# A change to a kernel

A Trainium2 kernel in Tile for eight cores. Each change is traced through the code before it is run; then its result is given, and at the end why.

## The inputs

From the reference program:

~~~python
D_MODEL = 1024
BATCH = 1
SEQ = 1024
DEPTH = 1
CHUNK = 64
Q_BLOCK = 128
N_DIFF_HEADS = 4
DIFF_HEAD_DIM = 64
ATTN_WIDTH = N_DIFF_HEADS * 2 * DIFF_HEAD_DIM
SSM_WIDTH = D_MODEL - ATTN_WIDTH
SSM_GROUP_CH = 16
SSM_GROUPS = SSM_WIDTH // SSM_GROUP_CH
SSM_STATE = 64
MIX_WIDTH = ATTN_WIDTH + SSM_WIDTH
IN_PROJ_WIDTH = 3 * ATTN_WIDTH + SSM_WIDTH
N_EXPERT_GROUPS = 4
EXPERTS_PER_GROUP = 8
N_EXPERTS = N_EXPERT_GROUPS * EXPERTS_PER_GROUP
INNER_TOP_K = 2
D_EXPERT = D_MODEL // 2
MOE_BLOCK = 128
LN_EPS = 1e-5
RMS_EPS = 1e-5
kernel_name = "hymba_style_diffattn_s5_hiermoe_deepnorm"
~~~

The reference program's inputs, by name, type and shape, before any split over the cores:

~~~text
x: bfloat16 [1, 1024, 1024]
w_in: bfloat16 [1, 1024, 2048]
lam_q1: bfloat16 [1, 64]
lam_k1: bfloat16 [1, 64]
lam_q2: bfloat16 [1, 64]
lam_k2: bfloat16 [1, 64]
subln_g: bfloat16 [1, 128]
ssm_a_re: bfloat16 [1, 32, 64]
ssm_a_im: bfloat16 [1, 32, 64]
ssm_log_dt: bfloat16 [1, 32]
ssm_b_re: bfloat16 [1, 32, 64, 16]
ssm_b_im: bfloat16 [1, 32, 64, 16]
ssm_c_re: bfloat16 [1, 32, 16, 64]
ssm_c_im: bfloat16 [1, 32, 16, 64]
ssm_d: bfloat16 [1, 32, 16]
w_glu: bfloat16 [1, 512, 512]
b_glu: bfloat16 [1, 512]
w_out: bfloat16 [1, 1024, 1024]
ln1_g: bfloat16 [1, 1024]
ln1_b: bfloat16 [1, 1024]
w_router_group: bfloat16 [1, 1024, 4]
w_router_expert: bfloat16 [1, 1024, 32]
w_exp_gate: bfloat16 [1, 32, 1024, 512]
w_exp_up: bfloat16 [1, 32, 1024, 512]
w_exp_down: bfloat16 [1, 32, 512, 1024]
ln2_g: bfloat16 [1, 1024]
ln2_b: bfloat16 [1, 1024]
~~~

## The kernel

This version passes the check below. Parts that the changes do not touch are left out, as marked.

~~~python
import math
from contextlib import ExitStack
import concourse.bass as bass
from concourse import masks, mybir
from concourse.kernels.custom_comms.operand import get_peer_info
from concourse.libnrt import PhysicalAddress, logical_to_physical_core_id
BF = mybir.dt.bfloat16
F32 = mybir.dt.float32
U32 = mybir.dt.uint32
AF = mybir.ActivationFunctionType
ALU = mybir.AluOpType
AX = mybir.AxisListType
# ... lines 13 to 18 stand in the diff
I32 = mybir.dt.int32
def input_shard_spec():
    g = (None, C8)
    return {
        "ssm_a_re": g + (None,),
        "ssm_a_im": g + (None,),
        "ssm_log_dt": g,
        "ssm_b_re": g + (None, None),
        "ssm_b_im": g + (None, None),
        "ssm_c_re": g + (None, None),
        "ssm_c_im": g + (None, None),
        "ssm_d": g + (None,),
    }
def kernel(tc, ins, outs):
    nc = tc.nc
    out = outs[0]
    pid = nc.partition_id()
    with ExitStack() as top:
        E = top.enter_context
        E(nc.allow_non_contiguous_dma(reason="small parameter loads"))
        E(nc.allow_low_precision(reason="bf16 operands"))
        const = E(tc.sbuf_pool(name="const", bufs=1))
        wexp = E(tc.sbuf_pool(name="wexp", bufs=1))
        pst = ExitStack()
        psA = pst.enter_context(tc.psum_pool(name="psA", bufs=2))
        psB = pst.enter_context(tc.psum_pool(name="psB", bufs=4))
        def pA():
            return psA.tile([128, 1024], F32, name="pa", tag="pa")
        def pB(shape=(128, 512), dt=F32):
            return psB.tile(list(shape), dt, name="pb", tag="pb")
        V = nc.vector
        G = nc.gpsimd
        S = nc.scalar
        _n = [0]
        pool_ = [None]
        def st(shape, dt=F32):
            _n[0] += 1
            return pool_[0].tile(list(shape), dt, name=f"sp{_n[0]}")
        def tt(o, a, b, op, eng=V):
            eng.tensor_tensor(out=o, in0=a, in1=b, op=op)
        def ts(o, a, s1, op0, s2=None, op1=None, eng=V):
            if op1 is None:
                eng.tensor_scalar(out=o, in0=a, scalar1=s1, scalar2=None, op0=op0)
            else:
                eng.tensor_scalar(out=o, in0=a, scalar1=s1, scalar2=s2, op0=op0, op1=op1)
        wout = const.tile([128, 8, 1024], BF, name="wout")
        wglu = const.tile([128, 4, 512], BF, name="wglu")
        bglu = const.tile([128, 4], BF, name="bglu")
        wrt = const.tile([128, 8, 36], BF, name="wrt")
        subg = const.tile([128, 1], BF, name="subg")
        x_own = const.tile([128, 1024], BF, name="x_own")
# ... lines 70 to 76 stand in the diff
        hd = nc.dram_tensor("hd", [1024, 1024], BF)
        yd = nc.dram_tensor("yd", [1024, 1024], BF)
        early = ExitStack()
        ep = early.enter_context(tc.sbuf_pool(name="early", bufs=1))
        xstk = ExitStack()
        xp = xstk.enter_context(tc.sbuf_pool(name="xp", bufs=1))
        x_sb = [xp.tile([128, 1024], BF, name=f"x{t}") for t in range(8)]
        xv = ins["x"][0].rearrange("(t p) d -> t p d", p=128)
        wqk = ep.tile([128, 8, 128], BF, name="wqk")
        wv = ep.tile([128, 8, 128], BF, name="wv")
        wu = ep.tile([128, 8, 64], BF, name="wu")
        win = ins["w_in"][0].rearrange("(k p) n -> p k n", p=128)
        are = ep.tile([128, 2], BF, name="are")
        aim = ep.tile([128, 2], BF, name="aim")
        ldt = ep.tile([128, 2], BF, name="ldt")
# ... lines 92 to 96 left out
        for g2 in range(2):
            nc.sync.dma_start(out=ldt[64 * g2:64 * g2 + 64, :],
                              in_=ins["ssm_log_dt"][:, g2::2].to_broadcast([64, 2]))
# ... lines 100 to 107 left out
        ident = const.tile([128, 128], BF, name="ident")
        masks.make_identity(nc, ident[:])
        for t in range(1, 8):
            G.dma_start(out=x_sb[t][:], in_=xv[t])
        nc.scalar.dma_start(out=wu[:], in_=win[:, :, bass.ds(pid * 64 + 1536, 64)])
        nc.scalar.dma_start(out=wqk[:, :, 0:64], in_=win[:, :, bass.ds(pid * 64, 64)])
        nc.scalar.dma_start(out=wqk[:, :, 64:128], in_=win[:, :, bass.ds(pid * 64 + 512, 64)])
        nc.sync.dma_start(out=wv[:], in_=win[:, :, bass.ds((pid >> 1) * 128 + 1024, 128)])
        nc.sync.dma_start(out=wglu[:], in_=ins["w_glu"][0].rearrange("(q a) n -> q a n", a=4))
        nc.sync.dma_start(out=bglu[:], in_=ins["b_glu"][0].rearrange("(q a) -> q a", a=4))
        for i, n in enumerate(("lam_q1", "lam_k1", "lam_q2", "lam_k2")):
            nc.sync.dma_start(out=lamv[:, i], in_=ins[n][0:1, :].to_broadcast([128, 64]))
# ... lines 120 to 122 left out
        nc.sync.dma_start(out=x_own[:], in_=ins["x"][0, bass.ds(pid * 128, 128), :])
        nc.sync.dma_start(out=wout[:, 0:4], in_=ins["w_out"][0, 0:512].rearrange("(h d) n -> d h n", d=128))
        nc.sync.dma_start(out=wout[:, 4:8], in_=ins["w_out"][0, 512:1024].rearrange("(q a) n -> q a n", a=4))
        zero = const.tile([128, 256], BF, name="zero")
        nc.vector.memset(zero[:], 0.0)
        hist = []
        def bounded(i_):
# ... lines 130 to 134 left out
            hist.append(i_)
        for e in range(4):
            for dst, nm, kk in ((Gw, "w_exp_gate", 8), (Uw, "w_exp_up", 8), (Dw, "w_exp_down", 4)):
                src = ins[nm][0, bass.ds(pid + 8 * e, 1)].rearrange("o (k p) f -> p (o k) f", p=128)
                for hf in range(2):
                    ks = slice(hf * kk // 2, (hf + 1) * kk // 2)
                    bounded(nc.sync.dma_start(out=dst[:, e, ks], in_=src[:, ks]))
            if e == 1:
                for t in range(8):
                    bounded(nc.sync.dma_start(out=yd[t * 128:t * 128 + 128].rearrange("p (a b) -> p a b", a=4), in_=zero[:].unsqueeze(1).to_broadcast([128, 4, 256])))
            if e == 0:
                for i, n in enumerate(("ln1_g", "ln1_b")):
                    bounded(nc.sync.dma_start(out=lnb[:, i], in_=ins[n][0:1, :].to_broadcast([128, 1024])))
                for i, n in enumerate(("ln2_g", "ln2_b")):
                    for c in range(2):
                        nc.sync.dma_start(out=lnb2[c * 64:c * 64 + 64, i], in_=ins[n][0:1, c * 512:c * 512 + 512].to_broadcast([64, 512]))
        mrow = const.tile([1, 128], BF, name="mrow")
        G.memset(mrow[:, 0:64], 1.0)
        G.memset(mrow[:, 64:128], 0.0)
        mneg = const.tile([1, 128], BF, name="mneg")
        G.memset(mneg[:, 0:64], 0.0)
# ... lines 156 to 161 stand in the diff
        V.tensor_copy(pairm[:, 64:128], pairm[:, 0:64])
        nhalf = const.tile([128, 4], F32, name="nhalf")
        G.memset(nhalf[:], -0.5)
        triu = const.tile([128, 128], BF, name="triu")
        masks.make_upper_triangular(nc, triu[:], 1.0, diag=False)
        ones = const.tile([128, 128], BF, name="ones")
        G.memset(ones[:], 1.0)
        info = const.tile([128, 8, 4, 4], BF, name="info")
        G.iota(info[:, :, :, 0], pattern=[[128, 8], [0, 4]], base=0, channel_multiplier=0,
               allow_small_or_imprecise_dtypes=True)
        G.iota(info[:, :, :, 1], pattern=[[0, 8], [0, 4]], base=0, channel_multiplier=1,
               allow_small_or_imprecise_dtypes=True)
        G.memset(info[:, :, :, 2], 1.0)
        thr = const.tile([128, 4, 7], F32, name="thr")
        G.iota(thr[:], pattern=[[0, 4], [128, 7]], base=128, channel_multiplier=0, allow_small_or_imprecise_dtypes=True)
# ... lines 177 to 179 left out
        G.memset(qT[64:128, :], 0.0)
        G.memset(kT[64:128, :], 0.0)
        G.memset(kT[64:65, :], 1.0)
        vA = ep.tile([128, 8, 129], BF, name="vA")
        G.memset(vA[:, :, 128:129], 1.0)
# ... lines 185 to 187 left out
        m4 = st([64, 4], BF)
        G.memset(m4[:], 1.0)
        G.affine_select(out=m4[:], in_=m4[:], pattern=[[-16, 4]], compare_op=ALU.is_ge, fill=0.0, base=0, channel_multiplier=1)
        G.affine_select(out=m4[:], in_=m4[:], pattern=[[16, 4]], compare_op=ALU.is_ge, fill=0.0, base=15, channel_multiplier=-1)
        ABx = st([128, 2, 2, 9, 64], BF)
        CAx = st([128, 2, 2, 8, 64], BF)
        G.memset(ABx[:], 0.0)
        G.memset(CAx[:], 0.0)
        def xtr(t):
            tp = pB((128, 8, 128), BF)
            for k in range(8):
                nc.tensor.transpose(tp[:, k], x_sb[t][:, k * 128:(k + 1) * 128], ident[:])
            tcs = slice(t * 128, (t + 1) * 128)
            V.tensor_copy(xT[:, 0:4, tcs], tp[:, 0:4])
            S.copy(xT[:, 4:8, tcs], tp[:, 4:8])
        def proj_u(n):
            cs = slice(n * 512, (n + 1) * 512)
            u_ps = pB((64, 512))
            for k in range(8):
                nc.tensor.matmul(u_ps[:], lhsT=wu[:, k], rhs=xT[:, k, cs], start=(k == 0), stop=(k == 7))
            upv = u_ps[:].rearrange("p (c a q) -> p q a c", a=4, q=2)
            S.copy(u2[0:64, :, n * 64:(n + 1) * 64], upv[:, 1])
            V.tensor_copy(u2[64:128, :, n * 64:(n + 1) * 64], upv[:, 0])
        def proj_qk(n):
            cs = slice(n * 512, (n + 1) * 512)
            q_ps = pB()
            for k in range(8):
                nc.tensor.matmul(q_ps[:], lhsT=wqk[:, k], rhs=xT[:, k, cs], start=(k == 0), stop=(k == 7))
            S.copy(qT[0:64, cs], q_ps[0:64])
            S.copy(kT[0:64, cs], q_ps[64:128])
        def proj_v(t4):
# ... lines 219 to 224 left out
            S.copy(vA[:, t4 * 4:t4 * 4 + 4, 0:128], v_ps[:])
        def row_max(qb):
            nk = (qb + 1) * 128
            qs = slice(qb * 128, qb * 128 + 128)
# ... lines 229 to 235 left out
            V.tensor_reduce(out=nma[:, qb:qb + 1], in_=s1[:, 0:nk], axis=AX.X, op=ALU.max, negate=True)
        def max_row(t4):
            rw = pB((1, 512))
            for q4 in range(4):
                nc.tensor.matmul(rw[:, q4 * 128:q4 * 128 + 128], lhsT=nma[:, 4 * t4 + q4:4 * t4 + q4 + 1], rhs=ident[:],
                                 start=True, stop=True)
            S.copy(qT[64:65, t4 * 512:t4 * 512 + 512], rw[:])
        def scores(qb):
            nk = (qb + 1) * 128
            qs = slice(qb * 128, qb * 128 + 128)
# ... lines 246 to 251 left out
            S.activation(PT[:, 0:nk], s2_[:, 0:nk], AF.Exp, scale=0.125)
            return PT
        def values(qb, PT):
# ... lines 255 to 257 left out
            rs = ep2.tile([128, 1], F32, name="rs")
            V.reciprocal(rs[:], ops[:, 128:129])
            S.mul(o_all[:, qb], ops[:, 0:128], rs[:, 0:1])
        ET = mybir.EngineType
        msched = ExitStack()
        msched.enter_context(tc.manual_schedule(engines={ET.PE, ET.DVE, ET.Activation}))
        for t in range(4):
            xtr(t)
        dt_ = st([128, 2])
        S.activation(dt_[:], ldt[:], AF.Exp)
        er = st([128, 2])
        tt(er[:], are[:], dt_[:], ALU.mult)
        ei = st([128, 2])
        tt(ei[:], aim[:], dt_[:], ALU.mult)
        th = st([128, 2])
        S.activation(th[:], er[:], AF.Tanh, scale=0.5)
        mag = st([128, 4])
        S.activation(mag[:, 0:2], er[:], AF.Exp)
        S.activation(mag[:, 2:4], er[:], AF.Exp, scale=8.0)
        tn = st([128, 8])
        ts(tn[:, 0:2], ei[:], 1.0 / TWO_PI, ALU.mult)
        ts(tn[:, 2:4], ei[:], 1.0 / TWO_PI, ALU.mult, 0.25, ALU.add)
        ts(tn[:, 4:6], ei[:], 0.5 / TWO_PI, ALU.mult)
        ts(tn[:, 6:8], ei[:], 8.0 / TWO_PI, ALU.mult)
        tr = st([128, 8])
        ts(tr[:], tn[:], MAGIC, ALU.add, MAGIC, ALU.subtract)
        tf = st([128, 8])
        tt(tf[:], tn[:], tr[:], ALU.subtract)
        ang = ep.tile([128, 2, 2, 128], F32, name="ang")
        for gp in range(2):
            ts(ang[:, 0, gp], iota[:], tf[:, 6 + gp:7 + gp], ALU.mult)
            ts(ang[:, 1, gp], iota[:], tf[:, 6 + gp:7 + gp], ALU.mult, 0.25, ALU.add)
        angr = st([128, 2, 2, 128])
        ts(angr[:], ang[:], MAGIC, ALU.add, MAGIC, ALU.subtract)
        tt(ang[:], ang[:], angr[:], ALU.subtract)
        sc = st([128, 6])
        SINS = TWO_PI * (1.0 - 2.0e-7)
        S.activation(sc[:], tf[:, 0:6], AF.Sin, scale=SINS)
        EsEc = ang
        S.activation(EsEc[:], ang[:], AF.Sin, scale=SINS)
        sin1, cos1, sinh_ = sc[:, 0:2], sc[:, 2:4], sc[:, 4:6]
        pw = st([128, 2, 2, 9])
# ... lines 300 to 303 left out
        om = st([128, 2])
        ts(om[:], th[:], -1.0, ALU.mult, 1.0, ALU.add)
        V.reciprocal(om[:], om[:])
        em1 = st([128, 2])
        tt(em1[:], om[:], th[:], ALU.mult)
        ts(em1[:], em1[:], 2.0, ALU.mult)
        nr = st([128, 2])
        tt(nr[:], em1[:], cos1, ALU.mult)
        s2 = st([128, 2])
        tt(s2[:], sinh_, sinh_, ALU.mult)
        ts(s2[:], s2[:], 2.0, ALU.mult)
        tt(nr[:], nr[:], s2[:], ALU.subtract)
        ni = pw[:, 1, :, 1]
        den = st([128, 2])
        t0 = st([128, 2])
# ... lines 319 to 321 left out
        V.reciprocal(den[:], den[:])
# ... lines 323 to 381 left out
        def expand(X, x0, l0, src, neg_im, eng):
            prr = pw[:, 0, :, l0:l0 + 8].unsqueeze(3).to_broadcast(eshp)
            pri = pw[:, 1, :, l0:l0 + 8].unsqueeze(3).to_broadcast(eshp)
            prc = pwn[:, :, l0:l0 + 8].unsqueeze(3).to_broadcast(eshp) if neg_im else prr
            br_, bi_ = (src[:, ri].unsqueeze(2).to_broadcast(eshp) for ri in range(2))
# ... lines 387 to 391 left out
            for g2 in range(2):
                pr = slice(64 * g2, 64 * g2 + 64)
                for gp in range(2):
                    o = 16 * (2 * gp + g2)
                    for ri, l_, r_, op in ((0, a, b, ALU.subtract), (1, c, d, ALU.subtract if neg_im else ALU.add)):
                        if neg_im:
                            xo = X[pr, ri, gp, x0:x0 + 8].rearrange("p l (c b) -> p l b c", c=4)[:, :, o // 4:o // 4 + 4]
                            l_v, r_v = (v_[pr, gp].rearrange("p l (b c) -> p l b c", c=4) for v_ in (l_, r_))
                        else:
                            xo, l_v, r_v = X[pr, ri, gp, x0:x0 + 8, o:o + 16], l_[pr, gp], r_[pr, gp]
                        tt(xo, l_v, r_v, op, eng)
        expand(ABx, 1, 0, Bb, False, V)
        expand(CAx, 0, 1, Cc, True, G)
        xstk.close()
        sp = early.enter_context(tc.sbuf_pool(name="mid", bufs=1, reuse_waits="tile"))
        pool_[0] = sp
        ep2 = early.enter_context(tc.sbuf_pool(name="mid2", bufs=2, reuse_waits="tile"))
# ... lines 409 to 411 left out
        def pair(X, ri, gp, i):
            return X[:, ri, gp, i:i + 2].rearrange("p l c -> p (l c)")
        WBT = st([128, 2, 2, 4, 128], BF)
        for ri in range(2):
            for gp in range(2):
                wps = pB((128, 4, 128), BF)
                for m in range(4):
                    nc.tensor.transpose(wps[:, m], pair(ABx, ri, gp, 7 - 2 * m), ident[:])
                S.copy(WBT[:, ri, gp], wps[:])
# ... lines 421 to 435 left out
        tt(gin[:, 1], tc2[:], td[:], ALU.subtract)
# ... lines 437 to 440 left out
        gsc = st([128, 2, 2, 128])
        for ri in range(2):
            for gp in range(2):
                V.tensor_tensor_scan(out=gsc[:, ri, gp], data0=mag[:, 2 + gp:3 + gp].to_broadcast([128, 128]),
                                     data1=gin[:, ri, gp], initial=0.0, op0=ALU.mult, op1=ALU.add)
        Hp = st([128, 2, 2, 128], BF)
        G.memset(Hp[:, :, :, 0:1], 0.0)
        tt(ta[:], gsc[:, 0], ec, ALU.mult)
        tt(tb[:], gsc[:, 1], es, ALU.mult)
        tt(Hp[:, 0, :, 1:128], ta[:, :, 0:127], tb[:, :, 0:127], ALU.subtract)
# ... lines 451 to 462 left out
        idsw = st([128, 2, 64], BF)
        S.copy(idsw[:, 0].rearrange("p (c b) -> p c b", c=4), ident[:, 64:128].rearrange("p (b c) -> p c b", c=4))
        S.copy(idsw[:, 1].rearrange("p (c b) -> p c b", c=4), ident[:, 0:64].rearrange("p (b c) -> p c b", c=4))
        KT = st([128, 4, 128], BF)
        S.copy(KT[:, 1:4], kps[:, 1:4].rearrange("p d y c -> p d (y c)"))
        V.scalar_tensor_tensor(out=KT[:, 0], in0=idsw[:].rearrange("p y c -> p (y c)"), scalar=dcol[:, 0:1],
                               in1=kps[:, 0].rearrange("p y c -> p (y c)"), op0=ALU.mult, op1=ALU.add)
        z_r = const.tile([128, 2, 4, 64], BF, name="z_r")
        o_r = const.tile([128, 8, 128], BF, name="o_r")
        with tc.collective(replica_groups=RG, shared_outs=[z_r[:], o_r[:]], sems=2) as cc:
            s1_, s0 = cc.sems
# ... lines 474 to 476 left out
            pts.append(scores(2))
# ... lines 478 to 487 left out
            pts.append(scores(3))
# ... lines 489 to 494 left out
            S.activation(sq[:], yps[:], AF.Square)
            ts(sq[:], sq[:], 0.044715, ALU.mult, 1.0, ALU.add)
            tt(sq[:], sq[:], yps[:], ALU.mult)
            S.activation(sq[:], sq[:], AF.Tanh, scale=math.sqrt(2.0 / math.pi))
            V.scalar_tensor_tensor(out=zv, in0=sq[:], scalar=1.0, in1=yps[:], op0=ALU.add, op1=ALU.mult)
            i1 = cc.remote_dma_broadcast_einops(z_r[:].rearrange("p q c m -> p (q c m)"),
                                                zT[:].rearrange("p s k a -> p (s k a)"), remote_sem=s1_,
                                                rearrange="R (q c b) (S m) -> S (R b) (q c m)",
                                                sizes={"q": 2, "c": 4, "S": 8})
            for qb in range(3, 8):
                if qb < 7:
                    pts.append(scores(qb + 1))
                values(qb, pts[qb])
            lp = const.tile([128, 2, 64], F32, name="lp")
            ls = const.tile([128, 2], F32, name="ls")
            tt(lp[:], lamv[:, 0::2, :], lamv[:, 1::2, :], ALU.mult)
            V.tensor_reduce(out=ls[:], in_=lp[:], axis=AX.X, op=ALU.add)
            le = const.tile([128, 2], F32, name="le")
            S.activation(le[:], ls[:], AF.Exp)
            nlam = const.tile([128, 1], F32, name="nlam")
            tt(nlam[:], le[:, 1:2], le[:, 0:1], ALU.subtract)
            ts(nlam[:], nlam[:], -LAM_INIT, ALU.add)
            sg4 = const.tile([128, 1], F32, name="sg4")
            ts(sg4[:], subg[:], 4.0 * (1.0 - LAM_INIT), ALU.mult)
            hbglu = const.tile([128, 4], F32, name="hbglu")
            ts(hbglu[:], bglu[:], 0.5, ALU.mult)
            i0 = cc.remote_dma_broadcast_einops(o_r[:], o_all[:], remote_sem=s0, rearrange="R p S f -> S p R f")
            cc.wait_inc(s1_, i1, acquire=[z_r[:]])
            cc.wait_inc(s0, i0, acquire=[o_r[:]])
        msched.close()
        zr = z_r[:].rearrange("p q c (k a) -> p c k a q", a=4)
        sT = const.tile([128, 4, 16, 4, 2], BF, name="sT")
        for a2 in range(4):
# ... lines 528 to 530 left out
            t_g = const.tile([128, 16, 4, 2], BF, name=f"t_g{a2 % 2}", tag=f"t_g{a2 % 2}")
            S.activation(t_g[:], gps[:], AF.Tanh, scale=0.25, bias=hbglu[:, a2:a2 + 1])
            V.scalar_tensor_tensor(out=sT[:, a2], in0=t_g[:], scalar=1.0, in1=zr[:, a2], op0=ALU.add, op1=ALU.mult)
        early.close()
        pst.close()
        psL = E(tc.psum_pool(name="psL", bufs=8, reuse_waits="tile"))
        def pL(shape=(128, 512), dt=F32):
            return psL.tile(list(shape), dt, name="pl", tag="pl")
        def warm(n):
            wt = pL()
            for _ in range(n):
                nc.tensor.matmul(wt[:], lhsT=ident[:], rhs=wout[:, 0, 0:512], start=True, stop=True)
        late = ExitStack()
        lt = late.enter_context(tc.sbuf_pool(name="late", bufs=1, reuse_waits="tile"))
# ... lines 545 to 623 stand in the diff
            gpen = lt.tile([128, 4], F32, name="gpen")
            ts(gpen[:], iota[:, 0:4], gif[:, 0:1], ALU.not_equal, -1e30, ALU.mult)
            elm = lt.tile([128, 4, 8], F32, name="elm")
            tt(elm[:], lps[:, 4:36].rearrange("p (g e) -> p g e", g=4), gpen[:].unsqueeze(2).to_broadcast([128, 4, 8]), ALU.add)
# ... lines 628 to 722 stand in the diff
            ye = lt2.tile([128, 1024], BF, name="ye")
            for n in range(2):
                cs = slice(n * 512, n * 512 + 512)
                yp = pL()
                for hb in range(4):
                    nc.tensor.matmul(yp[:], lhsT=hid[:, hb], rhs=wsel(Dw, hb, cs), start=(hb == 0), stop=(hb == 3))
                if n == 0:
                    S.mul(ye[:, cs], yp[:], slc[:, 3:4])
                else:
                    ts(ye[:, cs], yp[:], slc[:, 3:4], ALU.mult)
            G.indirect_dma_start(out=yd[:], out_offset=bass.IndirectOffsetOnAxis(ap=isx[:, 0:1], axis=0), in_=ye[:],
# ... lines 734 to 753 stand in the diff
                rm8 = lt.tile([128, 8], F32, name="rm8")
                V.max(out=rm8[:], in_=rem[:])
                ri8 = lt.tile([128, 8], U32, name="ri8")
                V.max_index(out=ri8[:], in_max=rm8[:], in_values=rem[:])
                rif = lt.tile([128, 1], F32, name="rif")
                V.tensor_copy(rif[:], ri8[:, 0:1])
                rii = lt.tile([128, 1], I32, name="rii")
                V.tensor_copy(rii[:], rif[:])
                sel = lt.tile([128, 4], F32, name="sel")
                ts(sel[:], iota[:, 0:4], rif[:, 0:1], ALU.is_equal)
                step = lt.tile([128, 4], F32, name="step")
                ts(step[:], sel[:], -128.0, ALU.mult)
                tt(pos4[:], pos4[:], step[:].unsqueeze(1).to_broadcast([128, 8, 4]), ALU.add)
                tt(rem[:, 0:4], rem[:, 0:4], step[:], ALU.add)
# ... lines 768 to 774 stand in the diff
                wx = lt.tile([128, 8], F32, name="wx")
                V.tensor_reduce(out=wx[:], in_=wsl[:], axis=AX.X, op=ALU.add)
                infx = lt.tile([128, 8, 4], BF, name="infx")
# ... lines 778 to 785 stand in the diff
                wx_ = lambda W_, k, c: W_[:, bass.ds(ereg, 1), k, c].rearrange("p o f -> p (o f)")
                down(wx_, gate_up(wx_, xe), isx, slc)
# ... lines 788 to 808 stand in the diff
                sp = pL((128, 2))
                nc.tensor.matmul(sp[:], lhsT=pairm[:], rhs=mv[:], start=True, stop=True)
                ms = lt.tile([128, 2], F32, name=f"ms{h}")
                V.tensor_copy(ms[:], sp[:])
                vr = lt.tile([128, 1], F32, name=f"vr{h}")
                V.scalar_tensor_tensor(out=vr[:], in0=ms[:, 0:1], scalar=ms[:, 0:1], in1=ms[:, 1:2], op0=ALU.mult, op1=ALU.subtract)
# ... lines 815 to 840 stand in the diff
~~~

## The check

Each version is built for the chip and then run in the instruction-level simulator with its race detector on. The run must end, and the outputs must be finite and agree with the reference within bounds. A version can fail by a data race, a semaphore race, a deadlock, NaN or inf, wrong values, a read of memory that it has not written, or a refusal by the build. The simulator fills memory that was never written with NaN and refuses most reads of bytes that still belong to an earlier tile. Tile gives a tile its slot at its first write; tiles of one tag take their slots in the order in which the code first writes them, while other ready work may be reordered; a deadlock over slots is found when the kernel is built.

## Change 1, to the kernel above

~~~diff
--- before.py
+++ after.py
@@ -13,6 +13,8 @@
 RG = [list(range(8))]
 C8 = ("core_a", "core_b", "hbm")
 ALPHA = 2.0 ** 0.25
+ALPHA_HI = 1.1875
+ALPHA_LO = ALPHA - ALPHA_HI
 LAM_INIT = 0.8 - 0.6 * math.exp(0.0)
 MAGIC = 12582912.0
 TWO_PI = 2.0 * math.pi
@@ -70,7 +72,6 @@
         lamv = const.tile([128, 4, 64], BF, name="lamv")
         lnb = const.tile([128, 2, 1024], BF, name="lnb")
         lnb2 = const.tile([128, 2, 512], BF, name="lnb2")
-        hres = const.tile([128, 2, 512], BF, name="hres")
         Gw = wexp.tile([128, 4, 8, 512], BF, name="Gw")
         Uw = wexp.tile([128, 4, 8, 512], BF, name="Uw")
         Dw = wexp.tile([128, 4, 4, 1024], BF, name="Dw")
@@ -156,6 +157,14 @@
         G.memset(mneg[:, 64:128], -30000.0)
         iota = const.tile([128, 128], F32, name="iota")
         G.iota(iota[:], pattern=[[1, 128]], base=0, channel_multiplier=0, allow_small_or_imprecise_dtypes=True)
+        ares = const.tile([128, 2, 128], BF, name="ares")
+        rsel = const.tile([128, 2, 2, 192], BF, name="rsel")
+        G.memset(rsel[:], 0.0)
+        for i, c_ in enumerate((ALPHA_HI, ALPHA_LO)):
+            S.mul(ares[:, i], ident[:], 4.0 * c_)
+            S.mul(rsel[:, :, i, 64:128], ident[:].rearrange("p (h m) -> p h m", h=2), c_)
+        iota8 = const.tile([128, 128, 8], BF, name="iota8")
+        G.iota(iota8[:], pattern=[[1, 128], [0, 8]], base=0, channel_multiplier=0, allow_small_or_imprecise_dtypes=True)
         pairm = const.tile([128, 128], F32, name="pairm")
         tt(pairm[:, 0:64], ident[:, 0:64], ident[:, 64:128], ALU.add)
         ts(pairm[:, 0:64], pairm[:, 0:64], 0.5, ALU.mult)
@@ -545,79 +554,88 @@
         hbf = lt.tile([128, 1024], BF, name="hbf")
         stg = ExitStack()
         lt = stg.enter_context(tc.sbuf_pool(name="stg1", bufs=1, reuse_waits="tile"))
+        msched = ExitStack()
+        msched.enter_context(tc.manual_schedule(engines={ET.PE, ET.DVE, ET.Activation}))
+        mix = [pL() for _ in range(2)]
+        for n in range(2):
+            cs = slice(n * 512, n * 512 + 512)
+            for i in range(2):
+                nc.tensor.matmul(mix[n][:], lhsT=ares[:, i], rhs=x_own[:, cs], start=(i == 0), stop=False)
+            for i in range(4, 8):
+                nc.tensor.matmul(mix[n][:], lhsT=sT[:, i - 4].rearrange("p k a q -> p (k a q)"), rhs=wout[:, i, cs],
+                                 start=False, stop=False)
+        warm(4)
         oc = lt.tile([128, 4, 128], F32, name="oc")
         V.scalar_tensor_tensor(out=oc[:], in0=o_r[:, 1::2], scalar=nlam[:, 0:1], in1=o_r[:, 0::2], op0=ALU.mult, op1=ALU.add)
         osq = lt.tile([128, 4, 128], F32, name="osq")
         ssum = lt.tile([128, 4], F32, name="ssum")
-        for hh in range(4):
+        for hh in range(2):
             S.activation(osq[:, hh], oc[:, hh], AF.Square, accum_out=ssum[:, hh:hh + 1])
+        tt(osq[:, 2:4], oc[:, 2:4], oc[:, 2:4], ALU.mult)
+        V.tensor_reduce(out=ssum[:, 2:4], in_=osq[:, 2:4], axis=AX.X, op=ALU.add)
         ts(ssum[:], ssum[:], 1.0 / 128.0, ALU.mult, 1e-5, ALU.add)
         rst = lt.tile([128, 4], F32, name="rst")
         G.tensor_tensor(out=rst[:], in0=ssum[:], in1=nhalf[:], op=ALU.pow)
         an = lt.tile([128, 4, 128], BF, name="an")
-        for hh in range(4):
-            ts(an[:, hh], oc[:, hh], rst[:, hh:hh + 1], ALU.mult)
-        aps = pL((128, 4, 128), BF)
-        for hh in range(4):
-            nc.tensor.transpose(aps[:, hh], an[:, hh], ident[:])
         aT = lt.tile([128, 4, 128], BF, name="aT")
-        ts(aT[:], aps[:], sg4[:, 0:1], ALU.mult)
-        mix = [pL() for _ in range(2)]
-        for n in range(2):
-            for i in range(4, 8):
-                nc.tensor.matmul(mix[n][:], lhsT=sT[:, i - 4].rearrange("p k a q -> p (k a q)"),
-                                 rhs=wout[:, i, n * 512:n * 512 + 512], start=(i == 4), stop=False)
+        ts(an[:, 0], oc[:, 0], rst[:, 0:1], ALU.mult)
+        S.mul(an[:, 2], oc[:, 2], rst[:, 2:3])
+        ts(an[:, 1], oc[:, 1], rst[:, 1:2], ALU.mult)
+        S.mul(an[:, 3], oc[:, 3], rst[:, 3:4])
+        aps = [pL((128, 2, 128), BF) for _ in range(2)]
+        for hh in (0, 2, 1, 3):
+            nc.tensor.transpose(aps[hh // 2][:, hh % 2], an[:, hh], ident[:])
+        ts(aT[:, 0:2], aps[0][:], sg4[:, 0:1], ALU.mult)
+        S.mul(aT[:, 2:4], aps[1][:], sg4[:, 0:1])
         for n in range(2):
             for i in range(4):
                 nc.tensor.matmul(mix[n][:], lhsT=aT[:, i], rhs=wout[:, i, n * 512:n * 512 + 512], start=False, stop=(i == 3))
-        def layernorm(src, base, base_scale, eps, gi, out16, nm_):
-            np_ = len(src)
-            w = 1024 // np_
-            r = lt.tile([128, 1024], F32, name=nm_ + "r")
-            nb_ = lt.tile([128, 1024], BF, name=nm_ + "nb")
-            stt = lt.tile([128, np_, 6], F32, name=nm_ + "st")
-            for n in range(np_):
-                cs = slice(n * w, n * w + w)
-                V.scalar_tensor_tensor(out=r[:, cs], in0=base[:, cs], scalar=base_scale, in1=src[n],
-                                       op0=ALU.mult, op1=ALU.add)
-                V.bn_stats(out=stt[:, n], in_=r[:, cs])
-            mv = lt.tile([128, 2], F32, name=nm_ + "mv")
-            V.bn_aggr(out=mv[:], in_=stt[:].rearrange("p a b -> p (a b)"))
-            rstd = lt.tile([128, 1], F32, name=nm_ + "rs")
-            ts(rstd[:], mv[:, 1:2], eps, ALU.add)
-            G.tensor_tensor(out=rstd[:], in0=rstd[:], in1=nhalf[:, 0:1], op=ALU.pow)
-            for n in range(np_):
-                cs = slice(n * w, n * w + w)
-                ts(nb_[:, cs], r[:, cs], mv[:, 0:1], ALU.subtract, rstd[:, 0:1], ALU.mult)
-                tt(nb_[:, cs], nb_[:, cs], lnb[:, gi, cs], ALU.mult)
-                tt(out16[:, cs], nb_[:, cs], lnb[:, gi + 1, cs], ALU.add)
-        layernorm([m[:] for m in mix], x_own, 4.0 * ALPHA, 16.0e-5, 0, hbf, "l1")
+        stt1 = lt.tile([128, 2, 6], F32, name="stt1")
+        for n in range(2):
+            V.bn_stats(out=stt1[:, n], in_=mix[n][:])
+        mv1 = lt.tile([128, 2], F32, name="mv1")
+        V.bn_aggr(out=mv1[:], in_=stt1[:].rearrange("p a b -> p (a b)"))
+        rs1 = lt.tile([128, 1], F32, name="rs1")
+        ts(rs1[:], mv1[:, 1:2], 16.0e-5, ALU.add)
+        G.tensor_tensor(out=rs1[:], in0=rs1[:], in1=nhalf[:, 0:1], op=ALU.pow)
+        nm1 = lt.tile([128, 1], F32, name="nm1")
+        V.scalar_tensor_tensor(out=nm1[:], in0=mv1[:, 0:1], scalar=-1.0, in1=rs1[:], op0=ALU.mult, op1=ALU.mult)
+        nb1 = lt.tile([128, 2, 512], BF, name="nb1")
+        S.activation(nb1[:, 1], mix[1][:], AF.Identity, scale=rs1[:, 0:1], bias=nm1[:, 0:1])
+        ts(nb1[:, 0], mix[0][:], rs1[:, 0:1], ALU.mult, nm1[:, 0:1], ALU.add)
         Wall = const.tile([128, 8, 32], BF, name="Wall")
         W32 = const.tile([128, 32], BF, name="W32")
-        hps = pL((128, 8, 128), BF)
-        for k in range(8):
-            nc.tensor.transpose(hps[:, k], hbf[:, k * 128:k * 128 + 128], ident[:])
+        hdv = hd[:].rearrange("(r p) f -> p r f", p=128)
         with tc.collective(replica_groups=RG, shared_outs=[hd[:], Wall[:]], sems=2) as cc:
             sh, sw = cc.sems
-            ih = cc.remote_dma_broadcast_einops(hd[:].rearrange("(r p) f -> p r f", p=128), hbf[:], remote_sem=sh,
-                                                repeat="R p f -> S p R f")
             hT = lt.tile([128, 8, 128], BF, name="hT")
-            V.tensor_copy(hT[:, 0:4], hps[:, 0:4])
-            S.copy(hT[:, 4:8], hps[:, 4:8])
+            ih = 0
+            hps = [pL((128, 4, 128), BF) for _ in range(2)]
+            for n in range(2):
+                cs = slice(n * 512, n * 512 + 512)
+                tt(nb1[:, n], nb1[:, n], lnb[:, 0, cs], ALU.mult)
+                tt(hbf[:, cs], nb1[:, n], lnb[:, 1, cs], ALU.add)
+                ih += cc.remote_dma_broadcast_einops(hdv[:, :, cs], hbf[:, cs], remote_sem=sh, repeat="R p f -> S p R f")
+                for k in range(4):
+                    nc.tensor.transpose(hps[n][:, k], hbf[:, n * 512 + k * 128:n * 512 + k * 128 + 128], ident[:])
+                if n == 0:
+                    S.copy(hT[:, 0:4], hps[0][:])
+            V.tensor_copy(hT[:, 4:8], hps[1][:])
             lps = pL((128, 36))
             for k in range(8):
                 nc.tensor.matmul(lps[:], lhsT=hT[:, k], rhs=wrt[:, k], start=(k == 0), stop=(k == 7))
+            warm(10)
             g8 = lt.tile([128, 8], F32, name="g8")
             G.memset(g8[:], -1e30)
             V.tensor_copy(g8[:, 0:4], lps[:, 0:4])
             gm8 = lt.tile([128, 8], F32, name="gm8")
             V.max(out=gm8[:], in_=g8[:])
+            ngm = lt.tile([128, 1], F32, name="ngm")
+            ts(ngm[:], gm8[:, 0:1], -1.0, ALU.mult)
             gi8 = lt.tile([128, 8], U32, name="gi8")
             V.max_index(out=gi8[:], in_max=gm8[:], in_values=g8[:])
             gif = lt.tile([128, 1], F32, name="gif")
             V.tensor_copy(gif[:], gi8[:, 0:1])
-            ngm = lt.tile([128, 1], F32, name="ngm")
-            ts(ngm[:], gm8[:, 0:1], -1.0, ALU.mult)
             gex = lt.tile([128, 4], F32, name="gex")
             gsum = lt.tile([128, 1], F32, name="gsum")
             S.activation(gex[:], g8[:, 0:4], AF.Exp, bias=ngm[:, 0:1], accum_out=gsum[:])
@@ -628,95 +646,82 @@
             em8 = lt.tile([128, 8], F32, name="em8")
             elf = elm[:].rearrange("p g e -> p (g e)")
             V.max(out=em8[:], in_=elf)
+            dm = lt.tile([128, 1], F32, name="dm")
+            tt(dm[:], em8[:, 1:2], em8[:, 0:1], ALU.subtract)
+            de = lt.tile([128, 1], F32, name="de")
+            S.activation(de[:], dm[:], AF.Exp)
             ei8 = lt.tile([128, 8], U32, name="ei8")
             V.max_index(out=ei8[:], in_max=em8[:], in_values=elf)
             eif = lt.tile([128, 2], F32, name="eif")
             V.tensor_copy(eif[:], ei8[:, 0:2])
-            dm = lt.tile([128, 1], F32, name="dm")
-            tt(dm[:], em8[:, 1:2], em8[:, 0:1], ALU.subtract)
-            de = lt.tile([128, 1], F32, name="de")
-            S.activation(de[:], dm[:], AF.Exp)
-            w1 = lt.tile([128, 2], F32, name="w1")
-            V.scalar_tensor_tensor(out=w1[:, 0:1], in0=de[:], scalar=1.0, in1=gsum[:], op0=ALU.add, op1=ALU.mult)
-            V.reciprocal(w1[:, 0:1], w1[:, 0:1])
-            tt(w1[:, 1:2], w1[:, 0:1], de[:], ALU.mult)
+            w1 = lt.tile([128, 1], F32, name="w1")
+            V.scalar_tensor_tensor(out=w1[:], in0=de[:], scalar=1.0, in1=gsum[:], op0=ALU.add, op1=ALU.mult)
+            W32b = lt.tile([128, 32], F32, name="W32b")
+            ts(W32b[:], iota[:, 0:32], eif[:, 1:2], ALU.is_equal, de[:, 0:1], ALU.mult)
+            V.reciprocal(w1[:], w1[:])
             W32a = lt.tile([128, 32], F32, name="W32a")
-            W32b = lt.tile([128, 32], F32, name="W32b")
-            ts(W32a[:], iota[:, 0:32], eif[:, 0:1], ALU.is_equal, w1[:, 0:1], ALU.mult)
-            ts(W32b[:], iota[:, 0:32], eif[:, 1:2], ALU.is_equal, w1[:, 1:2], ALU.mult)
-            tt(W32[:], W32a[:], W32b[:], ALU.add)
+            V.scalar_tensor_tensor(out=W32a[:], in0=iota[:, 0:32], scalar=eif[:, 0:1], in1=W32b[:], op0=ALU.is_equal, op1=ALU.add)
+            ts(W32[:], W32a[:], w1[:, 0:1], ALU.mult)
             iw = cc.remote_dma_broadcast_einops(Wall[:], W32[:], remote_sem=sw, repeat="R p f -> S p R f")
             cc.wait_inc(sw, iw, acquire=[Wall[:]])
             cc.wait_inc(sh, ih, acquire=[hd[:]])
-        stg.close()
-        stg = ExitStack()
-        lt = stg.enter_context(tc.sbuf_pool(name="stg2", bufs=1, reuse_waits="tile"))
         lt2 = stg.enter_context(tc.sbuf_pool(name="stg2b", bufs=2, reuse_waits="tile"))
-        for h in range(2):
-            for c in range(2):
-                nc.sync.dma_start(out=hres[c * 64:c * 64 + 64, h], in_=hbf[h * 64:h * 64 + 64, c * 512:c * 512 + 512])
         w4 = info[:, :, :, 3]
-        V.tensor_copy(w4.unsqueeze(3), Wall[:].rearrange("p t (g c) -> p t g c", c=8)[:, :, :, bass.ds(pid, 1)])
+        wmine = Wall[:].rearrange("p t (g c) -> p t g c", c=8)[:, :, :, bass.ds(pid, 1)].rearrange("p t g o -> p t (g o)")
         m4b = lt.tile([128, 9, 4], BF, name="m4b")
         G.memset(m4b[:, 8], 0.0)
-        ts(m4b[:, 0:8], w4, 0.0, ALU.is_gt)
+        ts(m4b[:, 0:8], wmine, 0.0, ALU.is_gt)
+        V.tensor_copy(w4, wmine)
         pps = pL((128, 9, 4))
         nc.tensor.matmul(pps[:], lhsT=triu[:], rhs=m4b[:], start=True, stop=False)
         for t in range(8):
             nc.tensor.matmul(pps[:, t + 1:9], lhsT=ones[:], rhs=m4b[:, t:t + 1].to_broadcast([128, 8 - t, 4]),
                              start=False, stop=(t == 7))
-        pos4 = lt.tile([128, 8, 4], F32, name="pos4")
         pen = lt.tile([128, 8, 4], F32, name="pen")
         ts(pen[:], m4b[:, 0:8], -4000.0, ALU.mult, 4000.0, ALU.add)
-        tt(pos4[:], pen[:], pps[:, 0:8], ALU.add)
-        rem = lt.tile([128, 8], F32, name="rem")
-        G.memset(rem[:], -4000.0)
-        ts(rem[:, 0:4], pps[:, 8], -128.0, ALU.add)
-        nxm = lt.tile([128, 4, 7], F32, name="nxm")
-        tt(nxm[:], pps[:, 8].unsqueeze(2).to_broadcast([128, 4, 7]), thr[:], ALU.is_gt)
-        nxf = lt.tile([128, 1], F32, name="nxf")
-        V.tensor_reduce(out=nxf[:], in_=nxm[:].rearrange("p a b -> p (a b)"), axis=AX.X, op=ALU.add)
-        nxi = lt.tile([128, 1], I32, name="nxi")
-        V.tensor_copy(nxi[:], nxf[:])
+        posb = lt.tile([128, 4, 8], BF, name="posb")
+        tt(posb[:].rearrange("p e t -> p t e"), pen[:], pps[:, 0:8], ALU.add)
         def slots(posc, infc, Q, s_):
-            for t in range(8):
-                ts(Q[:, t], iota[:], posc(t), ALU.is_equal)
+            tt(Q[:], iota8[:], posc.unsqueeze(1).to_broadcast([128, 128, 8]), ALU.is_equal)
             sl = pL((128, 4))
             for t in range(8):
-                nc.tensor.matmul(sl[:], lhsT=Q[:, t], rhs=infc(t), start=(t == 0), stop=(t == 7))
+                nc.tensor.matmul(sl[:], lhsT=Q[:, :, t], rhs=infc(t), start=(t == 0), stop=(t == 7))
             slc = lt.tile([128, 4], F32, name="slc" + s_)
             V.tensor_copy(slc[:], sl[:])
             ig = lt.tile([128, 1], I32, name="ig" + s_)
             tt(ig[:], slc[:, 0:1], slc[:, 1:2], ALU.add)
+            return ig, slc
+        def scatter_rows(slc, s_):
             iu = lt.tile([128, 1], F32, name="iu" + s_)
             ts(iu[:], slc[:, 2:3], -4096.0, ALU.mult, 4096.0, ALU.add)
             tt(iu[:], iu[:], slc[:, 0:1], ALU.add)
             isx = lt.tile([128, 1], I32, name="isx" + s_)
             tt(isx[:], iu[:], slc[:, 1:2], ALU.add)
-            return ig, isx, slc
+            return isx
         def gather(xg, ig):
             G.indirect_dma_start(out=xg[:], out_offset=None, in_=hd[:], in_offset=bass.IndirectOffsetOnAxis(ap=ig[:, 0:1], axis=0))
         def fetch(xg):
-            xtp = pL((128, 8, 128), BF)
+            xe = lt2.tile([128, 8, 128], BF, name="xe")
+            xtp = [pL((128, 4, 128), BF) for _ in range(2)]
             for k in range(8):
-                nc.tensor.transpose(xtp[:, k], xg[:, k * 128:k * 128 + 128], ident[:])
-            xe = lt2.tile([128, 8, 128], BF, name="xe")
-            V.tensor_copy(xe[:, 0:4], xtp[:, 0:4])
-            S.copy(xe[:, 4:8], xtp[:, 4:8])
+                nc.tensor.transpose(xtp[k // 4][:, k % 4], xg[:, k * 128:k * 128 + 128], ident[:])
+            V.tensor_copy(xe[:, 0:4], xtp[0][:])
+            S.copy(xe[:, 4:8], xtp[1][:])
             return xe
         def gate_up(wsel, xe, between=None):
             gp_ = pL((128, 4, 128))
             up_ = pL((128, 4, 128))
+            sil = lt2.tile([128, 4, 128], F32, name="sil")
+            hid = lt2.tile([128, 4, 128], BF, name="hid")
             for Wt_, pt_ in ((Gw, gp_), (Uw, up_)):
-                if Wt_ is Uw and between:
-                    between()
+                if Wt_ is Uw:
+                    S.activation(sil[:], gp_[:], AF.Silu)
+                    if between:
+                        between()
                 for hb in range(4):
                     for k in range(8):
                         nc.tensor.matmul(pt_[:, hb], lhsT=wsel(Wt_, k, slice(hb * 128, hb * 128 + 128)), rhs=xe[:, k],
                                          start=(k == 0), stop=(k == 7))
-            sil = lt2.tile([128, 4, 128], F32, name="sil")
-            S.activation(sil[:], gp_[:], AF.Silu)
-            hid = lt2.tile([128, 4, 128], BF, name="hid")
             tt(hid[:], sil[:], up_[:], ALU.mult)
             return hid
         def down(wsel, hid, isx, slc):
@@ -734,20 +739,33 @@
                                  in_offset=None, compute_op=ALU.add, bounds_check=1023, oob_is_err=False)
         pre = []
         for e in range(4):
-            Qe = lt.tile([128, 8, 128], BF, name=f"Q{e}")
-            ig, isx, slc = slots(lambda t: pos4[:, t, e:e + 1], lambda t: info[:, t, e], Qe, str(e))
+            Qe = lt.tile([128, 128, 8], BF, name=f"Q{e}")
+            ig, slc = slots(posb[:, e], lambda t: info[:, t, e], Qe, str(e))
             xg = lt.tile([128, 1024], BF, name=f"xg{e}")
             gather(xg, ig)
-            pre.append((xg, isx, slc))
+            pre.append((xg, slc))
+            warm(1)
+        warm(3)
+        isxs = [scatter_rows(pre[e][1], str(e)) for e in range(4)]
+        pos4 = lt.tile([128, 8, 4], F32, name="pos4")
+        tt(pos4[:], pen[:], pps[:, 0:8], ALU.add)
+        rem = lt.tile([128, 8], F32, name="rem")
+        G.memset(rem[:], -4000.0)
+        ts(rem[:, 0:4], pps[:, 8], -128.0, ALU.add)
+        nxm = lt.tile([128, 4, 7], F32, name="nxm")
+        tt(nxm[:], pps[:, 8].unsqueeze(2).to_broadcast([128, 4, 7]), thr[:], ALU.is_gt)
+        nxf = lt.tile([128, 1], F32, name="nxf")
+        V.tensor_reduce(out=nxf[:], in_=nxm[:].rearrange("p a b -> p (a b)"), axis=AX.X, op=ALU.add)
+        nxi = lt.tile([128, 1], I32, name="nxi")
+        V.tensor_copy(nxi[:], nxf[:])
         wsel = [lambda W_, k, c, e=e: W_[:, e, k, c] for e in range(4)]
-        with tc.manual_schedule(engines={ET.PE}):
-            hids, xes = [], [fetch(pre[0][0])]
-            for e in range(4):
-                hids.append(gate_up(wsel[e], xes[e], (lambda e=e: xes.append(fetch(pre[e + 1][0]))) if e < 3 else None))
-                if e >= 1:
-                    down(wsel[e - 1], hids[e - 1], *pre[e - 1][1:])
-            down(wsel[3], hids[3], *pre[3][1:])
-            warm(32)
+        hids, xes = [], [fetch(pre[0][0])]
+        for e in range(4):
+            hids.append(gate_up(wsel[e], xes[e], (lambda e=e: xes.append(fetch(pre[e + 1][0]))) if e < 3 else None))
+            if e >= 1:
+                down(wsel[e - 1], hids[e - 1], isxs[e - 1], pre[e - 1][1])
+        down(wsel[3], hids[3], isxs[3], pre[3][1])
+        msched.close()
         nx = nc.values_load(nxi[0:1, 0:1], min_val=0, max_val=28)
         with tc.If(nx > 0):
             with tc.For_i(0, nx, 1):
@@ -768,7 +786,7 @@
                 selb = sel[:].unsqueeze(1).to_broadcast([128, 8, 4])
                 psl = lt.tile([128, 8, 4], F32, name="psl")
                 tt(psl[:], pos4[:], selb, ALU.mult)
-                px = lt.tile([128, 8], F32, name="px")
+                px = lt.tile([128, 8], BF, name="px")
                 V.tensor_reduce(out=px[:], in_=psl[:], axis=AX.X, op=ALU.add)
                 wsl = lt.tile([128, 8, 4], F32, name="wsl")
                 tt(wsl[:], w4, selb, ALU.mult)
@@ -778,8 +796,9 @@
                 V.tensor_copy(infx[:, :, 0:3], info[:, :, 0, 0:3])
                 V.tensor_copy(infx[:, :, 3], wx[:])
                 ereg = nc.values_load(rii[0:1, 0:1], engines=[mybir.EngineType.PE], min_val=0, max_val=3)
-                Qx = lt.tile([128, 8, 128], BF, name="Qx")
-                ig, isx, slc = slots(lambda t: px[:, t:t + 1], lambda t: infx[:, t], Qx, "x")
+                Qx = lt.tile([128, 128, 8], BF, name="Qx")
+                ig, slc = slots(px[:], lambda t: infx[:, t], Qx, "x")
+                isx = scatter_rows(slc, "x")
                 xgx = lt.tile([128, 1024], BF, name="xgx")
                 gather(xgx, ig)
                 xe = fetch(xgx)
@@ -788,21 +807,29 @@
         stg.close()
         stg = ExitStack()
         lt = stg.enter_context(tc.sbuf_pool(name="stg3", bufs=1, reuse_waits="tile"))
-        mm = [lt.tile([128, 512], BF, name=f"mm{h}") for h in range(2)]
+        rr = [lt.tile([128, 8, 512], BF, name=f"rr{h}") for h in range(2)]
         fin = [lt.tile([128, 8, 512], BF, name=f"fin{h}") for h in range(2)]
         ob = [lt.tile([128, 512], BF, name=f"ob{h}") for h in range(2)]
+        mo = [pL() for _ in range(2)]
+        for h in range(2):
+            for i in range(2):
+                for c in range(2):
+                    nc.tensor.matmul(mo[h][:], lhsT=rsel[:, h, i, 64 - 64 * c:192 - 64 * c], rhs=hbf[:, c * 512:c * 512 + 512],
+                                     start=(i == 0 and c == 0), stop=False)
+        warm(16)
         ydv = yd[:].rearrange("(s h p) f -> h p s f", h=2, p=64)
         outv = out[0].rearrange("(r h p) f -> h p r f", h=2, p=64)
-        with tc.collective(replica_groups=RG, shared_outs=[t_[:] for t_ in mm + fin], shared_ins=[yd[:]], sems=4) as cc:
-            inc = [[cc.remote_dma_broadcast_einops(mm[h][c * 64:c * 64 + 64], ydv[h, :, :, c * 512:c * 512 + 512],
-                                                   remote_sem=cc.sems[h], reduce="R p S f -> S p f", op=ALU.add)
-                    for c in range(2)] for h in range(2)]
+        with tc.collective(replica_groups=RG, shared_outs=[t_[:] for t_ in rr + fin], sems=4) as cc:
+            inc = [sum([cc.remote_dma_broadcast_einops(rr[h][c * 64:c * 64 + 64], ydv[h, :, :, c * 512:c * 512 + 512],
+                                                       remote_sem=cc.sems[h], rearrange="R p S f -> S p R f")
+                        for c in range(2)]) for h in range(2)]
             for h in range(2):
-                cc.wait_inc(cc.sems[h], sum(inc[h]), acquire=[mm[h][:]], acquire_for_writing=[yd[:]] if h else [])
-                r = lt.tile([128, 512], F32, name=f"r{h}")
-                V.scalar_tensor_tensor(out=r[:], in0=hres[:, h], scalar=ALPHA, in1=mm[h][:], op0=ALU.mult, op1=ALU.add)
+                cc.wait_inc(cc.sems[h], inc[h], acquire=[rr[h][:]])
+            for h in range(2):
+                for j in range(8):
+                    nc.tensor.matmul(mo[h][:], lhsT=ident[:], rhs=rr[h][:, j], start=False, stop=(j == 7))
                 stt = lt.tile([128, 6], F32, name=f"stt{h}")
-                V.bn_stats(out=stt[:], in_=r[:])
+                V.bn_stats(out=stt[:], in_=mo[h][:])
                 mv = lt.tile([128, 2], F32, name=f"mv{h}")
                 V.bn_aggr(out=mv[:], in_=stt[:])
                 V.scalar_tensor_tensor(out=mv[:, 1:2], in0=mv[:, 0:1], scalar=mv[:, 0:1], in1=mv[:, 1:2], op0=ALU.mult, op1=ALU.add)
@@ -815,26 +842,22 @@
                 ts(vr[:], vr[:], -1.0, ALU.mult, 1e-5, ALU.add)
                 G.tensor_tensor(out=vr[:], in0=vr[:], in1=nhalf[:, 0:1], op=ALU.pow)
                 nb_ = lt.tile([128, 512], BF, name=f"nb{h}")
-                ts(nb_[:], r[:], ms[:, 0:1], ALU.subtract, vr[:, 0:1], ALU.mult)
+                ts(nb_[:], mo[h][:], ms[:, 0:1], ALU.subtract, vr[:, 0:1], ALU.mult)
                 tt(nb_[:], nb_[:], lnb2[:, 0], ALU.mult)
                 tt(ob[h][:], nb_[:], lnb2[:, 1], ALU.add)
-            for arm in tc.SwitchCoreId([ET.Pool, ET.SP]):
-                me = arm.logical % 8
-                to = PhysicalAddress.from_phys(logical_to_physical_core_id(arm.logical - me, arm.node_id_4), node_id=arm.node_id_4)
-                if me:
-                    peer = get_peer_info(arm.pa, to)
-                    for h in range(2):
+                S.copy(fin[h][:, 0], ob[h][:])
+                for arm in tc.SwitchCoreId([ET.Pool, ET.SP]):
+                    me = arm.logical % 8
+                    to = PhysicalAddress.from_phys(logical_to_physical_core_id(arm.logical - me, arm.node_id_4), node_id=arm.node_id_4)
+                    if me:
+                        peer = get_peer_info(arm.pa, to)
                         cc.remote_dma(fin[h][:, me], ob[h][:], remote_sem=cc.sems[2 + h], pid=peer.peer_pid,
                                       routing_id=peer.peer_routing_id, dma_engine_mask=peer.peer_dma_mask)
-                else:
-                    got = [get_peer_info(PhysicalAddress.from_phys(logical_to_physical_core_id(arm.logical + r, arm.node_id_4),
-                                                                   node_id=arm.node_id_4), to).peer_dma_mask for r in range(1, 8)]
-                    for h in range(2):
-                        for c in range(2):
-                            nc.sync.dma_start(out=outv[h, :, 0, c * 512:c * 512 + 512], in_=ob[h][c * 64:c * 64 + 64])
-                    for h in range(2):
+                    else:
+                        got = [get_peer_info(PhysicalAddress.from_phys(logical_to_physical_core_id(arm.logical + r, arm.node_id_4),
+                                                                       node_id=arm.node_id_4), to).peer_dma_mask for r in range(1, 8)]
                         cc.wait_inc(cc.sems[2 + h], sum(bin(m).count("1") for m in got), acquire=[fin[h][:]])
                         for c in range(2):
-                            nc.sync.dma_start(out=outv[h, :, 1:8, c * 512:c * 512 + 512], in_=fin[h][c * 64:c * 64 + 64, 1:8])
+                            nc.sync.dma_start(out=outv[h, :, :, c * 512:c * 512 + 512], in_=fin[h][c * 64:c * 64 + 64])
         stg.close()
         late.close()
~~~

### Trace

1. Inventory in diff order.
- Constants `ALPHA_HI/LO`; `hres` (2,048 B) goes.
- New `ares` (512 B), `rsel` (1,536 B), `iota8` (2,048 B).
- Stage 1: manual order for PE, DVE, Activation; `mix` starts with an `ares` matmul; squares, `an` and `aT` split over DVE and ACT; LayerNorm reads PSUM; `hd` goes out in two broadcasts on `sh`; `hps` becomes two tiles.
- Router: weight algebra reordered.
- Dispatch: `stg` stays open; `posb` and `Q` become bf16 with t innermost; `slots` is split; `silu` moves; `pos4`, `rem`, `nxi` move later.
- Overflow loop: `px` becomes bf16.
- Tail: `rr` [128, 8, 512] per half replaces `mm`; sums in PSUM `mo`; `shared_ins` and `acquire_for_writing` go; `S.copy(fin[h][:, 0], ...)`; the core switch moves into the h loop.

2. Constants. 1.1875 and 4.75 are exact in bf16, and `ALPHA_LO` is about 0.0017, so its rounding is negligible. `G.memset(rsel[:], 0.0)` precedes both `S.mul` writes of columns 64:128, a tracked overlap. For h=0, c=0 the slice 64:192 holds the scaled identity half, then zeros: output rows 0-63 take `hbf[0:64, 0:512]`. For h=1, c=1 the slice 0:128 holds zeros, then the half: rows 64-127 take `hbf[64:128, 512:1024]`. That is the removed `hres` layout.

3. Stage 1 PSUM. Do the accumulation groups clear each other? The Trainium skill's PSUM page says a starting matmul clears its 2 KiB bank's bits on the quadrants written. `mix[0]`, `mix[1]` and `warm(4)` each own a bank under `bufs=8`. `start=(i == 0)` comes once per bank and `stop=(i == 3)` last, so the groups stand apart. The transposes interleave 0,2,1,3 into two `aps` banks; nothing there accumulates.

4. Are the slots enough in program order? First writes: mix 2, warm 1, aps 2, hps 2, lps 1, making eight. The ninth, `warm(10)`, can take a slot whose readers, such as the `nb1` lines for `mix`, come earlier in the code. Next `pps` stays held past four `sl` and five warm tiles. Even if a ring gave the fourth `warm(1)` the slot of `pps`, PE would wait for `pos4`, `rem` and `nxm` on DVE; those need `slc3` and `pps`, both produced before that warm. No cycle. In `gate_up`, first writes run gp, xtp0, xtp1, up, then `yp`: at most five live.

5. Does manual order make a cross-engine cycle? ACT squares heads 0-1 and DVE does 2-3; `ts(ssum)` waits for ACT; Pool does the power; DVE and ACT each scale two heads. Every wait points backward in the code. `S.activation(sil...)` sits in the `Uw` trip, after all 32 `Gw` matmuls, and `hid` is written after the `Uw` matmuls. `xe` has two buffers: e=2's transpose copies reuse e=0's slot during `gate_up(1)`, after `gate_up(0)` is through. `hid` 2 reuses `hid` 0 after `down` 0, which was issued after `gate_up(1)`. Program order serves all of these.

6. LayerNorm 1. `nm1 = -mean*rs1`, then `mix*rs1 + nm1`; eps 16e-5 matches the factor 4. ACT reads `mix[1]` and DVE `mix[0]`, different banks. bn_stats takes one PSUM input of 512, legal on VectorE.

7. `hd` broadcasts. Can `sh` be met early? `ih +=` adds both increments and the only wait is on the total. Columns 0:512 and 512:1024 are disjoint and together fill `hd`.

8. Router. (iota==e0) + de·(iota==e1), times 1/((1+de)·gsum), equals the old weights. `W32b` is written before `W32a` reads it.

9. `wmine` merges `(g o)` with o of size 1. Whether the view accepts a trailing unit dimension of different step is not printed, but a merge with one element is a well-defined step-8 view. `w4` is written before `slots` reads `info`.

10. Does bf16 lose positions? Integers to 256 are exact; larger ones round to no less than 256, and unrouted ones sit near 4,000, so none falls into 0..127. In the overflow loop 200-128=72 is exact in `pos4` F32 before `px`; unrouted values stay above 3,000 after seven steps. The add-reduction into bf16 `px` falls under `E(nc.allow_low_precision(...))`. `Q[:, :, t]` is [128,128] at a 16-byte step, within one row per partition. The broadcast [128,1,8] to [128,128,8] matches `iota8`.

11. Space. Const nets +2,048 B. Keeping stage 1 open adds roughly 10 KiB beside `Q`, `xg` and the double buffers, after `early` closed. Stage 3 holds 16 KiB `rr` plus 16 KiB `fin`, after `stg.close()`. The early total cannot be formed from the printed lines; growth there is 2 KiB.

12. `yd` exchange. Which waits went? `shared_ins` and the release wait served the reducing form. The new form has `rearrange="R p S f -> S p R f"`, the very string used for `o_r`, with a local source [64, 8, 512] and destination [64, 8, 512] in `rr`. The local scatter-adds into `yd` precede it as tracked writes to the source. Nothing writes `yd` afterwards, so no write awaits the removed release. Each semaphore is waited to the sum over both c.

13. `mo`. Four `rsel` matmuls each cover 128×512, the first with start; eight identity matmuls add ranks 0..7 after `acquire=[rr[h][:]]`. Reordering outside manual mode cannot pass the same-tile dependency; `warm(16)` and `sp` own other banks.

14. `fin`. Does `S.copy` into slot 0 race with peers? They write `fin[h][:, me]` with me 1..7, disjoint bytes. Core 0's store reads slot 0: `acquire=[fin[h][:]]` covers the whole tile after the copy, so copy, acquire and store are ordered. Whether the collective object objects to a local write before acquire is not printed.

15. Does the per-half switch hang? Core 0's Pool and SP may block at h=0 until seven `ob[0]` arrive; peers send those with no wait on core 0's second half. Pool's h=1 power then runs. `sems[2]` and `sems[3]` keep the halves separate. `outv[h, :, :, ...]` is [64, 8, 512], equal to `fin[h][c*64:..]`.

16. Weighing. No printed line yields a race, a cycle or a changed value. The riskiest new access is `S.copy` into the shared `fin[h][:, 0]`, closed by disjoint slots and the full-tile acquire before the store; next is the view in step 9. The forecast is a pass, with residual risk in unseen builder rules.

Verdict before the run: it passes the check (chance of passing: 75 in 100).

### Result

The version passed the check.

## Why change 1 passed

A near version deadlocked:

~~~text
concourse.bass_interp.DeadlockException: Deadlock detected!
Tile pl_1820 (needed by I-1770, BassTileConditionalBlock from kernel.py::777) is waiting for a slot of tag 'pl' (without tag= or offset=, a tile's tag is its name) of pool 'psL' (bufs=8); only 2 of that tag's slots are held (by pl_1720, pl_1721), but this control-flow block can't start until as many are free as its body uses.
If the tiles on a line above must be live at the same time, raise bufs= for their tag or give some of them another tag.
[cut]
~~~

From that version to this one:

~~~diff
--- before.py
+++ after.py
@@ -766,11 +766,4 @@
                 down(wsel[e - 1], hids[e - 1], isxs[e - 1], pre[e - 1][1])
         down(wsel[3], hids[3], isxs[3], pre[3][1])
-        mo = [pL() for _ in range(2)]
-        for h in range(2):
-            for i in range(2):
-                for c in range(2):
-                    nc.tensor.matmul(mo[h][:], lhsT=rsel[:, h, i, 64 - 64 * c:192 - 64 * c], rhs=hbf[:, c * 512:c * 512 + 512],
-                                     start=(i == 0 and c == 0), stop=False)
-        warm(24)
         msched.close()
         nx = nc.values_load(nxi[0:1, 0:1], min_val=0, max_val=28)
@@ -818,4 +811,11 @@
         fin = [lt.tile([128, 8, 512], BF, name=f"fin{h}") for h in range(2)]
         ob = [lt.tile([128, 512], BF, name=f"ob{h}") for h in range(2)]
+        mo = [pL() for _ in range(2)]
+        for h in range(2):
+            for i in range(2):
+                for c in range(2):
+                    nc.tensor.matmul(mo[h][:], lhsT=rsel[:, h, i, 64 - 64 * c:192 - 64 * c], rhs=hbf[:, c * 512:c * 512 + 512],
+                                     start=(i == 0 and c == 0), stop=False)
+        warm(16)
         ydv = yd[:].rearrange("(s h p) f -> h p s f", h=2, p=64)
         outv = out[0].rearrange("(r h p) f -> h p r f", h=2, p=64)
~~~

The tight place is PSUM tag `pl`, with `bufs=8`. The loop body under `tc.If(nx > 0)` writes seven `pL` tiles per trip: one `sl` in `slots`, two `xtp` in `fetch`, `gp_` and `up_` in `gate_up`, and two `yp` in `down`.

The near version started the two `mo` accumulators before `nx = nc.values_load(...)` and kept them open for the closing matmuls after the loop. That leaves 8 − 2 = 6 free slots. Its message says the block "can't start until as many are free as its body uses", with 2 held by `pl_1720` and `pl_1721`. The message does not give variable names, but these must be the two `mo` tiles, since no other `pl` tile written before the block is used after it. They are released only after the block, so the build finds a cycle. The deciding rule comes from the message. The body's total of seven is counted from the code, since the message does not print it.

In the passing version `mo = [pL() for _ in range(2)]` and its first matmuls stand after the loop and `stg.close()`. Every `pl` tile written before the block has its last use before it too: `pps` ends at `nxm`, and the last `yp` at the scaling into `ye`. All eight slots can therefore come free.

On a chip. No chip run of this version is shown, and a pass in the simulator leaves that open.

The trace in hindsight. The forecast was right, but the slot argument missed the place where it mattered. Step 4 stopped before `tc.If`, and step 13 checked only the banks and order of `mo`, not its position after the block.

Step 1: "`Q` become bf16" is false, since `Qe` and `Qx` were bf16 tiles before the change; only their layout changed.

Step 4: "at most five live" is short, since `down` writes two `yp`, so its own list makes six names; eight slots still suffice.

Step 15: "Core 0's Pool and SP may block at h=0" is false for Pool. `cc.wait_inc` by default executes nothing; the stores reading `fin[h]` wait for the count.

The pass settles the doubts of steps 9 and 14 about the builder accepting the `(g o)` view and the copy into `fin[h][:, 0]`. Step 11 rested partly on left-out lines; the build shows the space fits.

To carry over. When PSUM tiles that a Tile conditional block's body does not use stay live across the block, add them to the number of same-tag tiles the block's body uses and compare the sum with `bufs`, because, as the message says, the block can't start until as many are free as its body uses.
